# A change to a kernel

A Trainium2 kernel in raw Bass. Each change is traced through the code before it is run; then its result is given, and at the end why.

## The inputs

From the reference program:

~~~python
D_MODEL = 1024
BATCH = 1
SEQ = 512
DEPTH = 1
CHUNK = 64
HEAD_DIM = 64
N_HEADS_FOX = 8
N_HEADS_CHUNK = 8
WIDTH_FOX = N_HEADS_FOX * HEAD_DIM
WIDTH_CHUNK = N_HEADS_CHUNK * HEAD_DIM
LEFT_CHUNKS = 8
BAND_CHUNKS = LEFT_CHUNKS + 1
REL_CLIP = 128
Q_BLOCK = 128
D_FF = 2816
CONV_WIDTH = 3
LN_EPS = 1e-5
N_MOD = 6
PROJ_SIZES = (WIDTH_FOX, WIDTH_FOX, WIDTH_FOX, N_HEADS_FOX,
              WIDTH_CHUNK, WIDTH_CHUNK, WIDTH_CHUNK, D_MODEL, D_MODEL)
PROJ_COLS = sum(PROJ_SIZES)
N_META = 16
EPS = 1e-6
ATT_HEADS = 8
ATT_KV_HEADS = 2
ATT_HEAD_DIM = 64
WINDOW = 128
WINDOW_CHUNKS = WINDOW // CHUNK
GLA_HEADS = 4
GLA_DK = 64
GLA_DV = 128
GLA_GATE_RANK = 16
GLA_GATE_TEMP = 16.0
ATT_Q = ATT_HEADS * ATT_HEAD_DIM
ATT_KV = ATT_KV_HEADS * ATT_HEAD_DIM
GLA_QK = GLA_HEADS * GLA_DK
GLA_V = GLA_HEADS * GLA_DV
SPLITS = (ATT_Q, ATT_KV, ATT_KV, GLA_QK, GLA_QK, GLA_V, GLA_V, GLA_GATE_RANK, D_MODEL, D_MODEL)
_drawn_inputs = setup_inputs
def setup_inputs(seed=0):
    out = dict(first_inputs(seed))
    for name, value in second_inputs(seed + 1).items():
        if name != "x":
            out[name + "_2"] = value
    return out
def setup_inputs(seed=0):
    import zlib
    import numpy as np
    out = dict(_drawn_inputs(seed))
    spreads = {}
    factors = {'rel_bias': 4.532,
     'conv_b': 8.0,
     'b_ada': 5.327,
     'ln1_b': 4.207,
     'ln2_b': 4.463,
     'ffn1_norm_2': 5.965,
     'mix_norm_2': 4.459,
     'gla_gate_b_2': 4.647,
     'gla_out_norm_2': 23.419,
     'att_sinks_2': 64.0,
     'ffn2_norm_2': 21.76}
    for name, (base, spread) in spreads.items():
        noise = np.random.default_rng([zlib.crc32(name.encode()), seed]).standard_normal(out[name].shape)
        drawn = base * np.exp(spread * noise) if base else spread * noise
        out[name] = __import__('jax').numpy.asarray(drawn.astype(out[name].dtype))
    for name, factor in factors.items():
        out[name] = (out[name] * factor).astype(out[name].dtype)
    return out
~~~

## The kernel

This version passes the check below. Parts that the changes do not touch are left out, as marked.

~~~python
from contextlib import ExitStack
import concourse.bass as bass
from concourse import mybir
FP32 = mybir.dt.float32
F32R = mybir.dt.float32r
BF16 = mybir.dt.bfloat16
ACT = mybir.ActivationFunctionType
ALU = mybir.AluOpType
AX = mybir.AxisListType
P = 128
D = 1024
KT = D // P
SEQ = 512
META = 16
TOK = SEQ + META
HALF = TOK // 2
NB = SEQ // P
HEAD = 64
# ... lines 19 to 21 left out
FT = D_FF // P
FH = FT // 2
# ... lines 24 to 58 left out
PRESUMMED = {"in": 0, "out1": 4, "down1": 9, "down3": 15}
TURNS = {"in": 0, "pair": 1, "two": 2}
COLUMNS = {"in": 0, "pair": 3, "two": 12}
# ... lines 62 to 96 left out
        self.c, self.at, self.words, self.held, self.n = chunk, array_index, words, held, n_batches
def plan():
    stages, c, held, seen = {}, 0, [0, 0], {}
# ... lines 100 to 107 left out
class At:
# ... lines 109 to 119 left out
    def odd(self):
        return self.base % 2
def build_program(nc, wts, wfg, wlow, wdown, wada, cond, vecs, xT, metaT, gate_w, band_rel, cf, cb, cw, cs, out):
    st, words = plan()
    n_chunks = len(words)
    with ExitStack() as ctx:
# ... lines 126 to 128 left out
        def sem(name):
            if name not in sems:
                sems[name] = ctx.enter_context(nc.semaphore(name))
            return sems[name]
# ... lines 133 to 142 left out
        with ExitStack() as over:
            SQ = sb("SQ", [P, KT, TOK], FP32, over)
# ... lines 145 to 147 left out
        CF = sb("CF", [P, 3 * P], FP32)
        mod = sb("mod", [P, ADA], FP32)
        mod1 = sb("mod1", [P, ADA], FP32)
        inv_d = sb("inv_d", [P, P], FP32)
# ... lines 152 to 161 left out
        ident, tri = CF[:, 0:P], CF[:, 2 * P:3 * P]
        with ExitStack() as over:
            G_hi = sb("G_hi", [P, FT, TOK], F32R, over)
            G_lo = sb("G_lo", [P, FT, TOK], F32R, over)
        with ExitStack() as over:
            N1 = sb("N1", [P, KT, TOK], FP32, over)
# ... lines 168 to 199 left out
        with ExitStack() as over:
# ... lines 201 to 205 left out
            ST = sb("ST", [P, SEQ], FP32, over)
            BC = sb("BC", [P, 2, KT], FP32, over)
            BS = sb("BS", [P, 4], FP32, over)
            SC = sb("SC", [P, 8 + 4, NB], FP32, over)
# ... lines 210 to 214 left out
            S = sb("S", [P, 2, GLA_CHUNKS, P], FP32, over)
# ... lines 216 to 240 left out
        PS = ctx.enter_context(nc.psum_tensor("PS", [P, 8, 512], FP32))
        w_loaded = [sem("w_loaded0"), sem("w_loaded1")]
        w_hi, w_lo = sem("w_hi"), sem("w_lo")
        w_used = sem("w_used")
# ... lines 245 to 249 left out
        def pview(b, m, tok):
            bank = 4 * b.odd + 2 * m
# ... lines 252 to 298 left out
        C_SQUARE, C_SPREAD, C_DEV1, C_INV1, C_SHIFT, C_VAR2, C_DEV2, C_INV2, C_MEAN, C_CROSS, C_VAR1, C_POWER = range(12)
# ... lines 300 to 303 left out
        def presum():
            return SQ[:, 0, 0:SEQ]
# ... lines 306 to 309 left out
        class Norm:
# ... lines 311 to 313 left out
            def sem(self, what):
                return sem(f"{self.family}_{what}")
# ... lines 316 to 332 left out
            def reach(self, what, value):
                return self.sem(what), value + sum(m.count(what) for m in norms[:self.number] if m.family == self.family)
            def src(self, k):
                return X[:, k, self.at:self.at + self.tok]
            def centred(self, k):
                return N1[:, k, 0:self.tok] if self.center and self.number else self.src(k)
# ... lines 339 to 344 left out
            def spread(self, bank):
                return PS[:, bank:bank + 1, :] if self.tok == SEQ else PS[:, bank:bank + 2, 0:HALF]
# ... lines 347 to 365 left out
        LN_IN, LN_1, LN_MID, LN_2, RMS_1, RMS_MIX, RMS_2, RMS_OUT = norms
        def wait_src(eng, n, k):
            if n.src_ready is None:
                eng.wait_ge(sem(f"x_loaded{k // 2}"), 16)
            elif isinstance(n.src_ready, int):
                eng.wait_ge(*norms[n.src_ready].reach("done", k + 1))
            else:
                eng.wait_ge(sem("residual"), RESIDUAL[n.src_ready] + k + 1)
        def kv_at(m, n):
            bank = 4 + 2 * m + (n - 1) % 2
# ... lines 376 to 399 left out
        def walk_ahead(eng, split, s, n, body, tail):
            after = words[s.c + 2 * n]
# ... lines 402 to 410 left out
        def walk(eng, split, s, n, per, body, after_first=None, ahead=False):
            end = s.c + n * per
            after = words[end] if end < n_chunks else 0
# ... lines 414 to 420 left out
            first = 0
            if ahead:
                chunks_of_round(0, per, s.words[0], True)
                first = 1
            if after_first is not None:
# ... lines 426 to 429 left out
                first = 1
# ... lines 431 to 439 left out
        def _(sp):
# ... lines 441 to 447 left out
            def load_stage(name):
# ... lines 449 to 461 left out
                if name in ("merge1", "merge2"):
                    first = 13 if name == "merge1" else 82
# ... lines 464 to 493 left out
            for part in range(2):
                for k0, k1 in STORES[part]:
                    sp.wait_ge(*RMS_OUT.reach("done", KT * part + k1))
                    sp.dma_start(out[:, k0:k1, out_cols(part)], SQ[:, k0:k1, out_cols(part)]).then_inc(sem("stored"), 16)
            sp.wait_ge(sem("stored"), 16 * (len(STORES[0]) + len(STORES[1])))
        @block.gpsimd
        def _(pool):
# ... lines 501 to 505 left out
            small_load(CB[:, :], cb, "const_loaded")
# ... lines 507 to 514 left out
            small_load(X[:, :, 0:META], metaT, "x_again")
            def low_parts(n, source):
                for k in range(KT):
                    pool.wait_ge(*n.reach("rounded", k + 1))
                    hi = H_hi[:, k, n.at:n.at + n.tok].bitcast(FP32)
# ... lines 520 to 525 stand in the diff
            small_load(CW[:, :], cw, "mix_const_loaded")
            small_load(GW[:, :], gate_w, "mix_const_loaded")
            pool.wait_ge(sem("mix_const_loaded"), 48)
        @block.tensor
        def _(pe):
            def mm(*a, **kw):
                return nc.tensor.matmul(*a, **kw)
            def chunk_ready(c):
                pe.wait_ge(w_lo, (c + 1).n)
            def group_free(s, b):
                sm, v = free_at(s, b)
                if not (isinstance(v, int) and v == 0):
# ... lines 538 to 545 left out
            def feature_tile(outs, slot, off, stride, ks, act_hi, act_lo, start=True, stop=True, ready=None):
                for n, k in enumerate(ks):
                    tile_ready(ready, k)
                    a = off + n * stride
                    wh, wl = W_hi[:, slot, a:a + P], W_lo[:, slot, a:a + P]
                    for m, (w, x) in enumerate(((wh, act_hi), (wh, act_lo), (wl, act_hi))):
                        for o, (t0, tn) in outs:
                            last = mm(o, w, x[:, k, t0:t0 + tn], start=start and n == 0 and m == 0,
                                      stop=stop and n == len(ks) - 1 and m == 2)
                return last
# ... lines 556 to 564 left out
            def outs_of(b, m, tok, at):
                v = pview(b, m, tok)
                return [(v[:, n, 0:tn], (at + t0, tn)) for n, (t0, tn) in enumerate(spans(tok))]
# ... lines 568 to 604 left out
                    statistic(n, 4, n.src, lambda k: wait_src(pe, n, k), n.sem("mean"))
                statistic(n, 6, lambda k: SQ[:, k, 0:n.tok], lambda k: pe.wait_ge(*n.reach("squared", k + 1)), n.sem("variance"))
# ... lines 607 to 736 left out
            def keep_clock(bank, n):
                for _ in range(n):
                    mm(PS[:, bank, 0:P], inv_d[:, :], ident, start=True, stop=True)
            def pair_sums():
# ... lines 741 to 745 left out
                last.then_inc(LN_1.sem("mean"), 1)
                pe.wait_ge(sem("pair_set"), 8)
                for k in range(KT):
# ... lines 749 to 752 left out
                    last = mm(PS[r + 32:r + 64, 3, :], SW[:, k, 1, :], SQ[:, k, 0:SEQ], start=k < 2, stop=k >= KT - 2,
                              skip_group_check=True)
                last.then_inc(LN_1.sem("variance"), 1)
# ... lines 756 to 761 left out
                for bank, col, ready in ((7, C_INV1, 4), (1, C_SHIFT, 5), (3, C_INV2, 9)):
                    pe.wait_ge(sem("norm_column"), COLUMNS["pair"] + ready)
# ... lines 764 to 766 left out
                    last.then_inc(sem("norm_spread"), 1)
                keep_clock(0, 7)
            def pair_up():
                s = st["up1"]
                def tile(k, kt):
                    c, b = At(s.c + k), At(k)
                    for m in range(2):
# ... lines 774 to 776 left out
                        for n, (w, x) in enumerate(((wh, xh), (wh, xl), (wl, xh))):
                            last = mm(PS[:, 4 * b.odd + 2 * m, :], w, x, start=kt == 0 and n == 0, stop=kt == KT - 1 and n == 2)
# ... lines 779 to 782 left out
                for kt in range(KT + PAIR_LAG):
                    if kt < KT:
                        tile_ready(normed(LN_MID), kt)
                        last = tile(0, kt)
                        if kt == KT - 1:
                            last.then_inc(w_used, 1)
                    if kt >= PAIR_LAG:
                        last = tile(1, kt - PAIR_LAG)
                last.then_inc(w_used, 1)
# ... lines 792 to 815 stand in the diff
                    last = nc.tensor.transpose(PS[:, 5, blk * HEAD:(blk + 1) * HEAD], rows[:, blk * P:(blk + 1) * P], ident[0:HEAD, 0:HEAD])
                last.then_inc(sem("norm_turned"), 1)
                keep_clock(bank, waits[1])
                pe.wait_ge(sem("norm_column"), COLUMNS[where] + 3)
                spread(cols).then_inc(sem("norm_spread"), 1)
                keep_clock(bank, waits[2])
            def first_norm():
                n = LN_IN
                for j in range(KT // 2):
                    pe.wait_ge(sem("presummed"), PRESUMMED["in"] + j + 1)
                    last = mm(PS[:, 4, :], inv_d[:, :], N2[:, j, 0:SEQ], start=j == 0, stop=j == KT // 2 - 1)
                last.then_inc(n.sem("mean"), 1)
                column_sums(n, "in", ST_IN, SC_IN)
            def spread(cols):
                for blk in range(NB):
                    last = mm(PS[:, 7, blk * P:(blk + 1) * P], cols[:, C_INV1, blk:blk + 1].to_broadcast([P, P]), ident,
                              start=True, stop=True)
                return last
# ... lines 834 to 837 left out
            def out_seven(part):
                pe.wait_ge(sem("presummed"), PRESUMMED["down3"] + (KT - 2) * (part + 1))
                if part == 0:
                    pe.wait_ge(psum_free[0], st["down3"].held[0] + KT // 2)
                out_sums(part, 0)
            def out_last(part):
                pe.wait_ge(*RMS_OUT.reach("squared", KT + part))
                out_sums(part, KT - 1).then_inc(RMS_OUT.sem("variance"), 1)
            def out_spread(part):
# ... lines 847 to 850 left out
                last.then_inc(sem("norm_spread"), 1)
            def down_last(s):
                def products(part, half, first, n):
                    ks = range(FH * half + first, FH * half + first + n)
                    return feature_tile([(last_bank(part), (SEQ // 2 * part, SEQ // 2))], half, first * P, P, ks, G_hi, G_lo,
                                        start=half == 0 and first == 0, stop=half == 1 and first + n == FH)
# ... lines 857 to 878 left out
                last.then_inc(n.sem("variance"), 1)
# ... lines 880 to 927 left out
            def gla_states(s):
                pe.wait_ge(sem("kl_ready"), 1)
                pe.wait_ge(*free_at(s, At(14)))
                for m in range(2):
                    for n in (0, 1, 3, 5, 7, 2, 4, 6):
                        blk, r = (NB, slice(0, META)) if n == 0 else ((n - 1) // 2, rows_of((n - 1) % 2))
# ... lines 934 to 949 left out
            def gla_out(m):
                bank = 6 - 2 * m
# ... lines 952 to 1013 left out
            def back_project(s, k, ready=None):
# ... lines 1015 to 1033 left out
                elif what == "gv":
                    bank = back_bank(b, 0)
# ... lines 1036 to 1077 left out
            def merge_one(name, branches, outputs_ready):
                s = st[name]
                with pe.Fori(0, 2) as i:
                    for mp in range(2):
                        k = 2 * mp
                        project(s, At(s.c + k, 4, i), At(k, 4, i), SEQ, META,
                                before_second=lambda: pe.wait_ge(psum_free[1], s.held[1]))
# ... lines 1085 to 1094 left out
                        last.then_inc(w_used, 1)
            def project_late(name, n, norm_of, tok, at):
                s = st[name]
# ... lines 1098 to 1103 left out
            def project_all(name, n, tok, at, act_hi=H_hi, act_lo=H_lo, ready=None):
                s = st[name]
                if ready is not None:
                    for k in range(2):
                        project(s, At(s.c + k), At(k), tok, at, act_hi, act_lo, ready=ready if k == 0 else None)
                with pe.Fori(0 if ready is None else 1, n) as i:
                    for k in range(2):
# ... lines 1111 to 1116 stand in the diff
                        for half in range(2):
                            c = At(s.c + 2 * b2 + half, 4 * step, i)
                            chunk_ready(c)
# ... lines 1120 to 1131 stand in the diff
            pe.wait_ge(sem("consts"), 1)
            first_norm()
            first_projections()
            s = st["forget"]
            for half in range(2):
                c = At(s.c + half)
                chunk_ready(c)
                last = feature_tile([(score_bank(1), (META, SEQ))], c.odd, 0, P, range(4 * half, 4 * half + 4),
                                    H_hi, H_lo, start=half == 0, stop=half == 1)
                last.then_inc(w_used, 1)
            s = st["first"]
# ... lines 1143 to 1145 left out
            pe.wait_ge(sem("const_loaded"), 48)
# ... lines 1147 to 1154 left out
            s = st["out1"]
            for k in range(4):
                project(s, At(s.c + k), At(k), SEQ, 0, M_hi, M_lo, ready=merged("merge1") if k == 0 else None)
                if k < 2:
                    pe.wait_ge(sem("pair_set"), 1 + 6 * k)
                    mm(PS[:, 5, k:k + 1], inv_d[:, :], BS[:, k:k + 1], start=True, stop=True).then_inc(sem("pair_bias"), 1)
# ... lines 1161 to 1167 stand in the diff
            def mixed():
                pe.wait_ge(sem("att_olo"), 4)
                pe.wait_ge(sem("og_normed"), GLA_HEADS)
                pe.wait_ge(sem("o2_lo"), 2)
            merge_one("merge2", [(O2A_hi, O2A_lo), (O2G_hi, O2G_lo)], mixed)
            project_all("out2", 2, SEQ, 0, M2_hi, M2_lo, ready=merged("merge2"))
            project_late("up3", FH, RMS_2, SEQ, META)
            down("down3", SEQ, HIDDEN["up3"])
        @block.scalar
        def _(act):
            def activate(*a, **kw):
                return nc.scalar.activation(*a, **kw)
            def split(c, size, free=False):
                act.wait_ge(w_loaded[c.odd], (c.half + 1) * 16)
                if not free and not (c.step == 0 and c.base < 2):
                    act.wait_ge(w_used, (c + -1).n)
                activate(W_hi[:, c.odd, 0:size], W_raw[:, c.odd, 0:size], ACT.Copy).then_inc(w_hi, 1)
            def used(c):
                act.wait_ge(w_used, (c + 1).n)
            def late_tile(n, k):
                wait_src(act, n, k)
                if n is RMS_1 and k == 0:
                    act.wait_ge(sem("x_again"), 32)
                activate(H_hi[:, k, n.at:n.at + n.tok], n.src(k), ACT.Copy, scale=n.gain(k)).then_inc(n.sem("rounded"), 1)
            def late_squares(n, ks):
                for k in ks:
                    wait_src(act, n, k)
                    activate(N1[:, k, 0:n.tok], n.src(k), ACT.Square).then_inc(n.sem("squared"), 1)
            def square_of(k):
                n = RMS_MIX
                wait_src(act, n, k)
                if k == 0:
                    act.wait_ge(sem("hidden_prod"), HIDDEN["up2"] + FH + 1)
                if k >= 4:
                    act.wait_ge(*n.reach("added", k - 3))
                activate(square_tile(k), n.src(k), ACT.Square).then_inc(n.sem("squared"), 1)
# ... lines 1204 to 1211 left out
                        activate(SQ[:, k, 0:n.tok], n.centred(k), ACT.Square).then_inc(n.sem("squared"), 1)
# ... lines 1213 to 1217 left out
                        activate(SQ[:, k, 0:n.tok], n.src(k), ACT.Square).then_inc(n.sem("squared"), 1)
# ... lines 1219 to 1314 left out
            def back_value(s, k, main):
# ... lines 1316 to 1323 left out
                bank = back_bank(b + 1, 0)
# ... lines 1325 to 1422 left out
            def merge_one(name, gate, m_hi):
                s = st[name]
                def body(i, step, k):
# ... lines 1426 to 1439 left out
                    else:
                        act.wait_ge(sem("merged_sum"), rnd + (MERGED[name] + 1))
                        activate(m_hi[:, bass.ds(2 * rnd, 2), :], TC[:, :, 0:SEQ], ACT.Copy).then_inc(sem("merged_hi"), 1)
                walk(act, split, s, 2, 4, body)
            def up_first(name):
                s = st[name]
                def body(i, step, k):
                    c, b = At(s.c + k, step, i), At(k, step, i)
                    if k == 1:
                        act.wait_ge(psum_free[0], i + (s.held[0] + 1))
# ... lines 1450 to 1458 left out
                def hidden(i):
                    act.wait_ge(sem("hidden_prod"), i + 2)
                    activate(G_hi[:, bass.ds(i * 2, 2), 0:SEQ], TC[:, :, 0:SEQ], ACT.Copy).then_inc(sem("hidden_hi"), 1)
                walk_ahead(act, split, s, FH, body, hidden)
            def up_second(name, tok, n, squares_left):
                s = st[name]
# ... lines 1465 to 1468 left out
                def body(i, step, k):
                    if k == 0:
                        act.wait_ge(psum_free[0], i + (s.held[0] + 1))
                        activate(TA[:, :, 0:tok], TA[:, :, 0:tok], ACT.Silu).then_inc(sem("hidden_silu"), 1)
                    else:
# ... lines 1474 to 1485 stand in the diff
                    if k == 0:
                        after_tile(0)
                    elif k >= 2:
                        after_tile(k - 1)
                after_tile(KT - 1)
            def first_norm():
                n = LN_IN
                for k in range(KT):
                    act.wait_ge(*n.reach("centred", k + 1))
                    activate(SQ[:, k, 0:SEQ], n.src(k), ACT.Square).then_inc(n.sem("squared"), 1)
                act.wait_ge(sem("consts"), 1)
                activate(SC_IN[:, C_SHIFT, 0:1], eps_ln[:, :], ACT.Sqrt)
                act.wait_ge(sem("norm_column"), COLUMNS["in"] + 2)
                activate(SC_IN[:, C_DEV1, :], SC_IN[:, C_VAR1, :], ACT.Sqrt, bias=eps_ln[:, :]).then_inc(n.sem("deviation"), 1)
                for two in range(KT // 2):
# ... lines 1501 to 1503 left out
                    for k in (2 * two, 2 * two + 1):
                        act.wait_ge(*n.reach("rounded", first_step(k, "tile")))
                        activate(H_hi[:, k, META:TOK], N2[:, k, 0:SEQ], ACT.Copy).then_inc(n.sem("rounded"), 1)
            def out_norm():
                n = RMS_OUT
                for k in range(KT - 1):
                    wait_src(act, n, k)
                    activate(SQ[:, k, 0:SEQ], n.src(k), ACT.Square).then_inc(n.sem("squared"), 1)
                activate(OUT_FREE, eps_rms[:, :], ACT.Sqrt)
                for part in range(2):
                    wait_src(act, n, KT - 1 + part)
                    activate(SQ[:, KT - 1, out_cols(part)], n.src(KT - 1)[:, out_cols(part)], ACT.Square).then_inc(n.sem("squared"), 1)
                    act.wait_ge(*n.reach("variance", part + 1))
                    two = slice(2 * part, 2 * part + 2)
                    activate(OUT_DEV[:, two], PS[:, two, 0], ACT.Sqrt, bias=eps_rms[:, :]).then_inc(n.sem("deviation"), 1)
            def pair_norm():
                one_, two = LN_1, LN_MID
                for k in range(KT):
                    act.wait_ge(*one_.reach("centred", k + 1))
                    activate(SQ[:, k, 0:SEQ], N1[:, k, 0:SEQ], ACT.Square).then_inc(one_.sem("squared"), 1)
                act.wait_ge(sem("norm_column"), COLUMNS["pair"] + 1)
                activate(SC[:, C_DEV1, :], SC[:, C_VAR1, :], ACT.Sqrt, bias=eps_ln[:, :]).then_inc(one_.sem("deviation"), 1)
                act.wait_ge(sem("norm_column"), COLUMNS["pair"] + 8)
                activate(SC[:, C_DEV2, :], SC[:, C_VAR2, :], ACT.Sqrt, bias=BS[:, 3:4]).then_inc(one_.sem("deviation"), 1)
                for k in range(KT):
                    act.wait_ge(*one_.reach("scaled", 2 * k + 2))
                    activate(H_hi[:, k, META:TOK], N1[:, k, 0:SEQ], ACT.Identity, bias=two.bias(k)).then_inc(two.sem("rounded"), 1)
                    activate(N1[:, k, 0:SEQ], N1[:, k, 0:SEQ], ACT.Identity, bias=two.bias(k)).then_inc(sem("pair_whole"), 1)
                    activate(one_.src(k), N2[:, k, 0:SEQ], ACT.Identity, bias=one_.bias(k))
            def scale_residual(name, n, per):
                s = st[name]
                def body(i, step, k):
                    if k == 0:
                        if name == "out1":
# ... lines 1538 to 1543 stand in the diff
            act.wait_ge(sem("cond_loaded"), 16)
            activate(silu_c[:, :], silu_c[:, :], ACT.Silu).then_inc(sem("silu_c"), 1)
            act.sem_inc(w_hi, 2)
            first_norm()
            act.wait_ge(sem("const_loaded"), 48)
            act.wait_ge(sem("consts"), 3)
            for at in range(0, P, 32):
                ins = activate(PICK[at:at + HEADS, :], ident[0:HEADS, 0:HEADS], ACT.Copy)
            s = st["first"]
# ... lines 1553 to 1557 left out
            activate(W_hi[:, 0, WF:WC], W_raw[:, 0, WF:WC], ACT.Copy).then_inc(sem("v_part"), 1)
# ... lines 1559 to 1568 left out
            for at in (0, HEAD):
                ins = activate(F2[at:at + HEADS, :], F[:, 2, :], ACT.Copy)
            ins.then_inc(sem("fox_decay_hi"), 1)
            weave(front_steps(), front_dense(s))
            act.wait_ge(sem("ada_used"), ADA)
            merge_one("merge1", GA, M_hi)
            scale_residual("out1", 2, 2)
            split(At(st["up1"].c + 1), WC)
# ... lines 1577 to 1583 stand in the diff
                for half in range(2):
                    split(At(s.c + 2 * f + half + 1), words[s.c + 2 * f + half + 1])
                    if f and half == 0:
                        late_tile(RMS_MIX, f - 1)
                        square_of(f - 1)
            late_tile(RMS_MIX, KT - 1)
            split(At(st["back"].c + 1), WC)
            square_of(KT - 1)
            back(st["back"])
            merge_one("merge2", GB, M2_hi)
            s = st["out2"]
# ... lines 1595 to 1604 left out
        def _(dve):
            vector = nc.vector
            def split(c, size):
                dve.wait_ge(w_hi, (c + 1).n)
                vector.tensor_tensor(W_lo[:, c.odd, 0:size], W_raw[:, c.odd, 0:size],
                                     W_hi[:, c.odd, 0:size].bitcast(FP32), ALU.subtract).then_inc(w_lo, 1)
            def used(c):
                dve.wait_ge(w_used, (c + 1).n)
            def late_tile(n, k):
                dve.wait_ge(*n.reach("rounded", k + 1))
                vector.scalar_tensor_tensor(out=H_lo[:, k, n.at:n.at + n.tok], in0=n.src(k), scalar=n.gain(k),
                                            in1=H_hi[:, k, n.at:n.at + n.tok].bitcast(FP32), op0=ALU.mult, op1=ALU.subtract
                                            ).then_inc(n.sem("done"), 1)
# ... lines 1618 to 1655 left out
                                             ALU.subtract).then_inc(n.sem("centred"), 1)
# ... lines 1657 to 1758 left out
            def scaled_pair(s, k, dst, done):
                used(At(s.c + k))
                b, g = BATCH_OF[k], BACK[k][1]
                bank = back_bank(b, 0)
# ... lines 1763 to 1961 left out
            def merge_one(name, m_hi, m_lo):
                s = st[name]
                dve.sem_inc(sem("merged_lo"), 1)
                def body(i, step, k):
# ... lines 1966 to 1978 left out
                    else:
                        dve.wait_ge(psum_free[1 - b.odd], (At(k - 1, step, i).half + s.held[1 - b.odd]) + 1)
                    for m in range(2):
                        for br in range(2):
                            tile = (TA, TB)[br][:, m, 0:SEQ]
                            ins = vector.tensor_tensor(tile, tile, PS[:, 4 * b.odd + 2 * m + br, :], ALU.mult)
                            if m == 1 and br == 1:
                                retire(ins, s, b)
                    dve.wait_ge(psum_free[b.odd], (b.half + s.held[b.odd]) + 1)
                    vector.tensor_tensor(TC[:, :, 0:SEQ], TA[:, :, 0:SEQ], TB[:, :, 0:SEQ], ALU.add
                                         ).then_inc(sem("merged_sum"), 1)
                    dve.wait_ge(sem("merged_hi"), rnd + (MERGED[name] + 1))
                    vector.tensor_tensor(m_lo[:, bass.ds(2 * rnd, 2), :], TC[:, :, 0:SEQ],
                                         m_hi[:, bass.ds(2 * rnd, 2), :].bitcast(FP32), ALU.subtract
                                         ).then_inc(sem("merged_lo"), 1)
                walk(dve, split, s, 2, 4, body)
            def residual_sum(name, tiles_per_batch, gain, tok, at):
# ... lines 1996 to 2001 stand in the diff
                    if name == "down3" and k == 3 and isinstance(i, int):
                        out_norm()
                        return
                    used(At(s.c + k, step, i))
                    if gain is not None and gain != 0.5 and (k == 0 or (tiles_per_batch == 1 and k == 1)):
                        dve.wait_ge(sem(f"{name}_alpha"), i + 1)
                    for m in range(tiles_per_batch):
# ... lines 2009 to 2011 left out
                        if gain is None:
                            ins = vector.tensor_tensor(halves(x, tok), ps, halves(x, tok), ALU.add)
# ... lines 2014 to 2019 left out
                    dve.sem_inc(psum_free[b.odd], 1)
# ... lines 2021 to 2024 left out
            def add_to_presum(i, m):
                if isinstance(i, int) and i == 0:
                    if m == 1:
                        vector.tensor_tensor(presum(), LN_2.src(0), LN_2.src(1), ALU.add).then_inc(sem("presummed"), 1)
                elif not isinstance(i, int):
                    dve.wait_ge(sem("presummed"), i * 2 + (PRESUMMED["down1"] + m - 1))
                    x = X[:, bass.ds(i * 2 + m, 1), META:TOK].rearrange("p o t -> p (o t)")
                    vector.tensor_tensor(presum(), presum(), x, ALU.add).then_inc(sem("presummed"), 1)
                elif m == 0:
                    dve.wait_ge(sem("presummed"), PRESUMMED["down1"] + KT - 3)
                    vector.tensor_tensor(presum(), presum(), LN_2.src(KT - 2), ALU.add).then_inc(sem("presummed"), 1)
            def out_squares(part):
                first, cols = PRESUMMED["down3"] + (KT - 2) * part, out_cols(part)
                for k in range(1, KT - 1):
                    dve.wait_ge(*RMS_OUT.reach("squared", k + 1))
                    if k > 1:
                        dve.wait_ge(sem("presummed"), first + k - 1)
                    vector.tensor_tensor(SQ[:, 0, cols], SQ[:, 0, cols], SQ[:, k, cols], ALU.add).then_inc(sem("presummed"), 1)
            def column_rows(n, rows):
                dve.wait_ge(*n.reach("variance", 1))
                vector.tensor_copy(rows[:, :], PS[0:HEAD, 6, :]).then_inc(sem("norm_rows"), 1)
            def column_total(where, cols):
                dve.wait_ge(sem("norm_turned"), TURNS[where] + 1)
                vector.tensor_copy(cols[:, C_MEAN:C_POWER + 1, :].rearrange("p (h c) b -> p h c b", h=2), turned()
                                   ).then_inc(sem("norm_column"), 1)
                dve.wait_ge(sem("norm_column"), COLUMNS[where] + 1)
                vector.tensor_tensor(cols[:, C_VAR1, :], cols[:, C_VAR1, :], cols[:, C_MEAN, :], ALU.add).then_inc(sem("norm_column"), 1)
# ... lines 2052 to 2066 stand in the diff
                        after_tile(k - 2)
                for k in range(KT - 2, KT):
                    after_tile(k)
            def out_norm():
                n = RMS_OUT
                def last_tile(part):
                    x = n.src(KT - 1)[:, out_cols(part)]
                    vector.scalar_tensor_tensor(out=x, in0=last_bank(part), scalar=0.5, in1=x, op0=ALU.mult, op1=ALU.add
                                                ).then_inc(sem("residual"), 1)
                def inverse(part):
                    two = slice(2 * part, 2 * part + 2)
                    dve.wait_ge(*n.reach("deviation", part + 1))
                    vector.reciprocal(OUT_INV[:, two], OUT_DEV[:, two]).then_inc(n.sem("inverse"), 1)
                def scale(part, k0, k1):
                    dve.wait_ge(sem("norm_spread"), SPREADS["out"] + part + 1)
# ... lines 2082 to 2093 left out
                dve.wait_ge(sem("residual"), RESIDUAL["down3"] + KT)
# ... lines 2095 to 2141 left out
            def pair_norm():
                one_, two = LN_1, LN_MID
                dve.wait_ge(*one_.reach("mean", 1))
                for k in range(KT):
                    vector.tensor_tensor(N1[:, k, 0:SEQ], one_.src(k), PS[:, 1, :], ALU.subtract).then_inc(one_.sem("centred"), 1)
# ... lines 2147 to 2151 left out
                    ins.then_inc(sem("norm_column"), 1)
                    dve.wait_ge(sem("norm_column"), COLUMNS["pair"] + n)
# ... lines 2154 to 2168 left out
                vector.reciprocal(c(C_INV2), c(C_DEV2)).then_inc(sem("norm_column"), 1)
                for k in range(KT):
                    if k == 0:
                        dve.wait_ge(sem("norm_spread"), SPREADS["pair"] + 1)
# ... lines 2173 to 2175 left out
                        dve.wait_ge(sem("norm_spread"), SPREADS["pair"] + 2)
# ... lines 2177 to 2180 left out
                        dve.wait_ge(sem("norm_spread"), SPREADS["pair"] + 3)
# ... lines 2182 to 2260 left out
                    vector.tensor_tensor(n.src(k), n.src(k), PS[:, 4, :], ALU.subtract).then_inc(n.sem("centred"), 1)
# ... lines 2262 to 2269 left out
                dve.wait_ge(sem("const_loaded"), 48)
                first_modulation(0)
                dve.wait_ge(sem("norm_spread"), SPREADS["in"] + 1)
# ... lines 2273 to 2292 left out
            vector.memset(inv_d[:, :], 1.0 / D).then_inc(sem("consts"), 1)
# ... lines 2294 to 2302 left out
            dve.wait_ge(w_used, 1)
# ... lines 2304 to 2314 left out
            vector.tensor_tensor(F[:, 0, :], F[:, 0, :], F[:, 1, :], ALU.subtract).then_inc(sem("gate_logsig"), 1)
            dve.wait_ge(sem("gate_logsig"), 1)
            vector.tensor_tensor_scan(F[:, 2, :], one[0:HEADS, :].to_broadcast([HEADS, SEQ]), F[:, 0, :], 0.0,
                                      ALU.mult, ALU.subtract).then_inc(sem("fox_scan"), 1)
            dve.wait_ge(sem("fox_decay_hi"), 1)
            for at in (0, HEAD):
                vector.tensor_tensor(F2[at + 32:at + 32 + HEADS, :], F[:, 2, :], F2[0:HEADS, :].bitcast(FP32), ALU.subtract
# ... lines 2322 to 2324 left out
            dve.wait_ge(sem("mod_rest"), 1)
            merge_one("merge1", M_hi, M_lo)
            pair_residual()
            pair_norm()
# ... lines 2329 to 2335 stand in the diff
                b = At(f)
                for half in range(2):
                    split(At(s.c + 2 * f + half + 1), words[s.c + 2 * f + half + 1])
                used(At(s.c + 2 * f + 1))
                x = halves(X[:, f, :], TOK)
                vector.scalar_tensor_tensor(out=x, in0=pview(b, 0, TOK), scalar=0.5, in1=x, op0=ALU.mult, op1=ALU.add
                                            ).then_inc(sem("residual"), 1)
                dve.wait_ge(sem("residual"), RESIDUAL["down2"] + f + 1)
                dve.sem_inc(psum_free[f % 2], 1)
                late_tile(RMS_MIX, f)
                if f >= 2:
                    add_square(f - 1)
            split(At(st["back"].c + 1), WC)
# ... lines 2349 to 2352 left out
            for k in range(4):
                split(At(s.c + k + 1), words[s.c + k + 1])
                used(At(s.c + k))
                for t in (2 * k, 2 * k + 1):
                    x = X[:, t, META:TOK]
                    vector.tensor_tensor(x, PS[:, 4 * (k % 2) + 2 * (t % 2), :], x, ALU.add).then_inc(sem("residual"), 1)
# ... lines 2359 to 2364 left out
def kernel(**inputs):
# ... lines 2366 to 2406 left out
    ident = np.eye(P, dtype=np.float32)
# ... lines 2408 to 2413 left out
    reach = (kpos // CHUNK <= qpos // CHUNK) & (kpos // CHUNK >= qpos // CHUNK - 2)
# ... lines 2415 to 2449 left out
~~~

## The check

Each version is built for the chip and then run in the instruction-level simulator with its race detector on. The run must end, and the outputs must be finite and agree with the reference within bounds. A version can fail by a data race, a semaphore race, a deadlock, NaN or inf, wrong values, a read of memory that it has not written, or a refusal by the build. The simulator fills memory that was never written with NaN and refuses most reads of bytes that still belong to an earlier tile.

## Change 1, to the kernel above

~~~diff
--- before.py
+++ after.py
@@ -520,6 +520,15 @@
                     pool.wait_ge(sem("pair_whole"), k + 1)
                     nc.gpsimd.tensor_tensor(H_lo[:, k, n.at:n.at + n.tok], source(k), hi, ALU.subtract).then_inc(n.sem("done"), 1)
             low_parts(LN_MID, lambda k: N1[:, k, 0:SEQ])
+            for k in range(1, KT - 1):
+                pool.wait_ge(*LN_2.reach("squared", k + 1))
+                if k > 1:
+                    pool.wait_ge(sem("seven_added"), k - 1)
+                nc.gpsimd.tensor_tensor(SQ[:, 0, 0:SEQ], SQ[:, 0, 0:SEQ], SQ[:, k, 0:SEQ], ALU.add).then_inc(sem("seven_added"), 1)
+            pool.wait_ge(sem("rest_row"), 1)
+            for k in range(1, KT):
+                pool.wait_ge(*LN_2.reach("centred", k + 1))
+                nc.gpsimd.tensor_tensor(LN_2.centred(k), LN_2.centred(k), ST[:, :], ALU.subtract).then_inc(sem("seven_added"), 1)
             pool.wait_ge(w_used, st["back"].c)
             pool.wait_ge(sem("hidden_lo"), 2 * FH)
             small_load(RESET[:, :], cs, "mix_const_loaded")
@@ -792,24 +801,39 @@
                 with pe.Fori(1, FH) as i:
                     for k in range(2):
                         project(s, At(s.c + k, 2, i), At(k, 2, i), SEQ, META)
-            def column_norm(n, after):
+            def token_sums(bank, tile, start, stop):
+                for blk in range(NB):
+                    last = mm(PS[:, bank, blk:blk + 1], tile[:, blk * P:(blk + 1) * P], inv_d[:, 0:1], start=start, stop=stop,
+                              skip_group_check=True)
+                return last
+            def seven_mean():
                 pe.wait_ge(sem("presummed"), PRESUMMED["down1"] + KT - 2)
-                mm(PS[:, 1, :], inv_d[:, :], presum(), start=True, stop=False)
-                wait_src(pe, n, KT - 1)
-                last = mm(PS[:, 1, :], inv_d[:, :], n.src(KT - 1), start=False, stop=True)
-                last.then_inc(n.sem("mean"), 1)
+                mm(PS[:, 1, :], inv_d[:, :], presum(), start=True, stop=True).then_inc(LN_2.sem("mean"), 1)
+            def shifted_norm(n, after):
+                pe.wait_ge(sem("seven_added"), KT - 2)
+                token_sums(5, SQ[:, 0, 0:SEQ], True, False)
+                pe.wait_ge(*n.reach("centred", KT))
+                token_sums(6, N1[:, KT - 1, 0:SEQ], True, True).then_inc(sem("rest_sums"), 1)
                 for g in range(2):
                     pe.wait_ge(psum_free[g], after[g])
-                column_sums(n, "two", ST[0:HEAD, :], SC)
+                pe.wait_ge(*n.reach("squared", KT))
+                token_sums(5, SQ[:, KT - 1, 0:SEQ], False, True).then_inc(n.sem("variance"), 1)
+                pe.wait_ge(sem("rest_column"), 1)
+                for blk in range(NB):
+                    last = mm(PS[:, 3, blk * P:(blk + 1) * P], SC[:, C_MEAN, blk:blk + 1].to_broadcast([P, P]), ident,
+                              start=True, stop=True)
+                last.then_inc(sem("rest_sums"), 1)
+                pe.wait_ge(sem("norm_column"), COLUMNS["two"] + 2)
+                spread(SC).then_inc(sem("norm_spread"), 1)
+                keep_clock(0, 12)
             def column_sums(n, where, rows, cols):
                 for k in range(KT):
                     pe.wait_ge(*n.reach("squared", k + 1))
                     r = 32 * (k % 2)
                     last = mm(PS[r:r + 32, 6, :], inv_d[:, 0:32], SQ[:, k, 0:SEQ], start=k < 2, stop=k >= KT - 2, skip_group_check=True)
                 last.then_inc(n.sem("variance"), 1)
-                bank, waits = {"in": (3, (3, 6, 5)), "two": (0, (2, 2, 12))}[where]
-                if where == "in":
-                    pe.wait_ge(sem("const_loaded"), 48)
+                bank, waits = 3, (3, 6, 5)
+                pe.wait_ge(sem("const_loaded"), 48)
                 keep_clock(bank, waits[0])
                 pe.wait_ge(sem("norm_rows"), TURNS[where] + 1)
                 for blk in range(NB):
@@ -1111,6 +1135,14 @@
                         project(s, At(s.c + k, 2, i), At(k, 2, i), tok, at, act_hi, act_lo)
             def down(name, tok, held):
                 s = st[name]
+                def last_half(b, c):
+                    def products(first, n):
+                        return feature_tile(outs_of(b, 0, tok, 0), c.odd, first * P, P, range(first, first + n), G_hi, G_lo,
+                                            start=first == 0, stop=False)
+                    products(0, 5)
+                    seven_mean()
+                    products(5, KT - 5).then_inc(sem("rest_sums"), 1)
+                    products(KT, FH - KT).then_inc(w_used, 1)
                 def tiles(i, step, n):
                     for b2 in range(n):
                         b = At(b2, 2 * step, i)
@@ -1120,12 +1152,17 @@
                             if half == 0:
                                 group_free(s, b)
                             pe.wait_ge(sem("hidden_lo"), held + ((FH - 1) // 2 + 1 if half == 0 else FH))
+                            if name == "down1" and isinstance(i, int) and b2 == 1 and half == 0:
+                                last_half(b, c)
+                                continue
                             ks = range(FH * half, FH * half + FH)
                             feature_tile(outs_of(b, 0, tok, 0), c.odd, 0, P, ks, G_hi, G_lo,
                                          start=half == 0, stop=half == 1).then_inc(w_used, 1)
-                whole = KT // 2 - (name == "down3")
+                whole = KT // 2 - (name != "down2")
                 with pe.Fori(0, whole) as i:
                     tiles(i, 1, 2)
+                if name == "down1":
+                    tiles(whole, 1, 2)
                 if name == "down3":
                     tiles(whole, 1, 1)
                     down_last(s)
@@ -1161,7 +1198,7 @@
             pair_sums()
             pair_up()
             down("down1", SEQ, HIDDEN["up1"])
-            column_norm(LN_2, st["up2"].held)
+            shifted_norm(LN_2, st["up2"].held)
             project_late("up2", FH, RMS_1, TOK, 0)
             down("down2", TOK, HIDDEN["up2"])
             back(st["back"])
@@ -1474,12 +1511,16 @@
                         act.wait_ge(sem("hidden_prod"), i + (HIDDEN[name] + 2))
                         activate(G_hi[:, bass.ds(i * 2, 2), 0:tok], TC[:, :, 0:tok], ACT.Copy).then_inc(sem("hidden_hi"), 1)
                 walk(act, split, s, FH, 2, body, root)
-            def column_norm(n, after_tile):
-                for k in range(KT):
+            def shifted_squares(n, ks):
+                for k in ks:
                     act.wait_ge(*n.reach("centred", k + 1))
                     activate(SQ[:, k, 0:SEQ], n.centred(k), ACT.Square).then_inc(n.sem("squared"), 1)
-                act.wait_ge(sem("norm_column"), COLUMNS["two"] + 2)
+            def shifted_norm(n, after_tile):
+                shifted_squares(n, (KT - 1,))
+                act.wait_ge(sem("norm_column"), COLUMNS["two"] + 1)
                 activate(SC[:, C_DEV1, :], SC[:, C_VAR1, :], ACT.Sqrt, bias=eps_ln[:, :]).then_inc(n.sem("deviation"), 1)
+                act.wait_ge(sem("rest_sums"), 3)
+                activate(ST[:, :], PS[:, 3, :], ACT.Copy).then_inc(sem("rest_row"), 1)
                 for k in range(KT):
                     act.wait_ge(*n.reach("scaled", k + 1))
                     activate(n.src(k), N2[:, k, 0:SEQ], ACT.Identity, bias=n.bias(k)).then_inc(n.sem("done"), 1)
@@ -1538,6 +1579,8 @@
                             act.wait_ge(sem("x_again"), 32)
                         activate(X[:, bass.ds(i * (KT // n), KT // n), META:TOK], X[:, bass.ds(i * (KT // n), KT // n), META:TOK],
                                  ACT.Copy, scale=ALPHA).then_inc(sem(f"{name}_alpha"), 1)
+                    if name == "down1" and isinstance(i, int) and i == n - 1 and k == 2:
+                        shifted_squares(LN_2, range(KT - 1))
                 walk(act, split, s, n, per, body, ahead=name == "down1")
             def only_split(name, n, per):
                 walk(act, split, st[name], n, per, lambda i, step, k: None)
@@ -1577,7 +1620,7 @@
             pair_norm()
             up_first("up1")
             scale_residual("down1", 4, 4)
-            column_norm(LN_2, lambda k: late_tile(RMS_1, k))
+            shifted_norm(LN_2, lambda k: late_tile(RMS_1, k))
             up_second("up2", TOK, RMS_1, range(KT))
             s = st["down2"]
             for f in range(KT):
@@ -1996,6 +2039,10 @@
                 s = st[name]
                 n, per = (2, 2) if tiles_per_batch == 2 else (4, 4)
                 def body(i, step, k):
+                    if name == "down1" and isinstance(i, int) and i == n - 1 and k == 2:
+                        dve.wait_ge(*LN_2.reach("mean", 1))
+                        dve.wait_ge(sem("rest_sums"), 1)
+                        shifted_tiles(LN_2, range(KT - 1))
                     if tiles_per_batch == 1 and k % 2 == 0:
                         return
                     b = At(k if tiles_per_batch == 2 else k // 2, 2, i)
@@ -2052,15 +2099,27 @@
             def column_inverse(n, cols):
                 dve.wait_ge(*n.reach("deviation", 1))
                 vector.reciprocal(cols[:, C_INV1, :], cols[:, C_DEV1, :]).then_inc(sem("norm_column"), 1)
-            def column_norm(n, after_tile):
-                dve.wait_ge(*n.reach("mean", 1))
-                for k in range(KT):
-                    vector.tensor_tensor(n.centred(k), n.src(k), PS[:, 1, :], ALU.subtract).then_inc(n.sem("centred"), 1)
-                column_rows(n, ST[0:HEAD, :])
-                column_total("two", SC)
+            def shifted_tiles(n, ks):
+                for k in ks:
+                    vector.scalar_tensor_tensor(out=n.centred(k), in0=PS[:, 1, :], scalar=-KT / (KT - 1.0), in1=n.src(k),
+                                                op0=ALU.mult, op1=ALU.add).then_inc(n.sem("centred"), 1)
+            def shifted_norm(n, after_tile):
+                shifted_tiles(n, (KT - 1,))
+                dve.wait_ge(sem("rest_sums"), 2)
+                vector.tensor_copy(SC[:, C_MEAN, :], PS[:, 6, 0:NB]).then_inc(sem("rest_column"), 1)
+                dve.wait_ge(sem("rest_column"), 1)
+                vector.tensor_tensor(SC[:, C_SQUARE, :], SC[:, C_MEAN, :], SC[:, C_MEAN, :], ALU.mult).then_inc(sem("rest_column"), 1)
+                dve.wait_ge(sem("rest_column"), 2)
+                dve.wait_ge(*n.reach("variance", 1))
+                vector.tensor_tensor(SC[:, C_VAR1, :], PS[:, 5, 0:NB], SC[:, C_SQUARE, :], ALU.subtract).then_inc(sem("norm_column"), 1)
                 column_inverse(n, SC)
+                dve.wait_ge(sem("rest_sums"), 3)
+                vector.tensor_tensor(n.centred(0), n.centred(0), PS[:, 3, :], ALU.subtract).then_inc(sem("rest_column"), 1)
+                dve.wait_ge(sem("rest_column"), 3)
                 dve.wait_ge(sem("norm_spread"), SPREADS["two"] + 1)
                 for k in range(KT):
+                    if k:
+                        dve.wait_ge(sem("seven_added"), KT - 2 + k)
                     vector.scalar_tensor_tensor(out=N2[:, k, 0:SEQ], in0=n.centred(k), scalar=n.gain(k), in1=PS[:, 7, :],
                                                 op0=ALU.mult, op1=ALU.mult).then_inc(n.sem("scaled"), 1)
                     if k >= 2:
@@ -2329,7 +2388,7 @@
             dve.wait_ge(sem("merged_lo"), 5)
             up_first("up1")
             residual_sum("down1", 1, "g2", SEQ, META)
-            column_norm(LN_2, lambda k: late_tile(RMS_1, k))
+            shifted_norm(LN_2, lambda k: late_tile(RMS_1, k))
             up_second("up2", TOK, RMS_1)
             s = st["down2"]
             for f in range(KT):
~~~

### Trace

1. The hunks, in order.
 - Pool: adds `SQ[:, k]` into `SQ[:, 0]` for k=1..6 (`seven_added` 1..6), then subtracts `ST` from `N1` tiles 1..7 after `rest_row` (`seven_added` 7..13).
 - PE: `column_norm` becomes `token_sums`, `seven_mean` and `shifted_norm`, on banks 1, 5, 6, 3, 7 and 0. `column_sums` loses its "two" case.
 - PE `down`: for "down1" the last round is peeled, and tile 7 half 0 is cut into 5+3+3 products around `seven_mean`.
 - ACT: squares for tiles 0..6 move into round 3, k==2; tile 7, the Sqrt and a copy of bank 3 to `ST` follow.
 - DVE: shifted tiles 0..6 move to the same place; the columns come from banks 5 and 6. The call sites are renamed.

2. Does the peeled `down1` cover the same products? `whole = 4 - 1 = 3`, the Fori runs i=0..2, then `tiles(3, 1, 2)` runs tiles 6 and 7. `last_half` covers ks 0..4, 5..7, 8..10 at offsets 0, 5P, 8P. Only `first == 0` starts, none stops, and half 1 continues with `start=False`, `stop=True`. `w_used` rises once. The bank is 4 for the odd batch; `seven_mean` writes bank 1, so its start cannot clear bank 4's bits. This closes.

3. Does `seven_mean` get its count? It waits for 9+6=15. DVE gives one at i=0, two each at i=1 and i=2, and one at i=3, m==0: six above 9, which is 15. Tile 6 belongs to k=1, before the new block at k==2. DVE then waits for `mean` and `rest_sums` 1. PE reaches both with chunk 14, which was split before that body if `walk` splits ahead, as the calls `split(At(... + half + 1))` do elsewhere. The lines of `walk` for this are left out. Nothing printed shows a cycle: PE's half 0 needs no result of tile 7.

4. Can `SQ[:, 0]` be overwritten while it holds the presum? PE reads `presum()` and increments `mean`; DVE waits for it before `centred` 1; ACT waits for `centred` before squaring into tile 0. Pool then waits for `squared` k+1, and each add after the first waits for `seven_added` k-1. At k=1 `squared` 2 also covers tile 0, and at k=6 the wait is 5. PE waits for 6. This is ordered, and Pool operands are all SBUF.

5. Who orders `N1`, `ST` and the columns? DVE writes `N1[7]` and increments `centred` 8; PE sums it into bank 6 (`rest_sums` 2) and DVE copies to `C_MEAN` (`rest_column` 1). PE spreads it to bank 3 (`rest_sums` 3), ACT copies to `ST` (`rest_row` 1), and only then Pool subtracts from tiles 1..7. ACT's squares precede that copy on its FIFO queue. DVE handles tile 0, waits `rest_column` 3, and for k waits `6 + k`, matching Pool's 7..13. `norm_column` gives 12+1 at VAR1 and 12+2 at the inverse, which are the values ACT and PE wait for. The semaphores close.

6. Are the banks free at the new writes? Banks 5 and 6 are written before the `psum_free` waits. `down1` uses `4 * b.odd + 2 * m` with m=0 and 512 tokens, so banks 0 and 4. Bank 6 belonged to `up1`, whose DVE reads precede the `down1` reads on DVE's FIFO. `centred` 8 comes after those. `seven_added` 6 likewise places bank 5 after the pair stage. `keep_clock(0, 12)` follows both `psum_free` waits.

7. Do two engines meet in bank 3? After `rest_sums` 3, ACT runs `activate(ST[:, :], PS[:, 3, :], ACT.Copy)` and DVE runs `tensor_tensor(n.centred(0), n.centred(0), PS[:, 3, :], ...)`. ACT starts its copy right after the Sqrt that raises `deviation`; DVE needs only a 4-column reciprocal after that same signal. No wait orders the two reads, and 512 columns make an overlap likely. The Trainium skill's PSUM page counts simultaneous ScalarE and VectorE reads of one bank and quadrant as a collision with wrong data. Whether the simulator's detector reports a pair of reads is not shown. This remains a real hazard on the chip and a possible earlier failure here.

8. Is the algebra right? Tiles 0..6 sum to 7·128=896 elements. Bank 1 holds that sum / 1024; times 8/7 it is their mean, as `-KT / (KT - 1.0)` says. The shifted values of seven tiles sum to zero, so the remaining mean is tile 7's sum / 1024, and the variance is all eight squares / 1024 less its square. Bank 5 must therefore hold the seven-tile sum plus tile 7's.

9. Does bank 5 accumulate them? `token_sums(5, SQ[:, 0, 0:SEQ], True, False)` issues four matmuls, each with `start=True`, into `PS[:, 5, blk:blk + 1]`, blk=0..3. Each has M=128, so it writes all four quadrants. By the Trainium skill on PSUM, a starting matmul clears written-bits over the whole 2 KiB bank on those quadrants, then sets its own column.
 - blk 0: column 0 set.
 - blk 1: column 0 cleared, column 1 set.
 - blk 2: column 1 cleared, column 2 set.
 - blk 3: column 2 cleared, only column 3 set.
 The data of all four stay.

10. Then `token_sums(5, SQ[:, KT - 1, 0:SEQ], False, True)` writes with `start=False`. Columns 0, 1 and 2 have clear bits, so they are overwritten by tile 7's sum alone. Column 3 is added correctly. Could something set the bits between? The matmuls between go to bank 6, `down1`'s last products to bank 4, and no VectorE write changes bits. Nothing does. `skip_group_check=True` only silences a check of groups; it does not restore bits. Bank 6 is unaffected, since it never accumulates.

11. What follows? For tokens 0..383 the variance is about one eighth of its value less a small square. It stays non-negative: with s the sum of 128 values, the squares / 1024 are at least s²/(128·1024), above s²/1024². The Sqrt is finite and the inverse is near 2.8 times too large. `N2` scaled by it becomes `n.src(k)` for the residual stream, so `X` for three of four blocks is wrong into `down2`, the attention and the output. A later RMS norm cannot cancel it, because `n.bias(k)` and the branch outputs do not scale with it.

12. Weighing: the bit clearing in bank 5 is certain on every schedule and gives finite wrong values. The shared read of bank 3 could be met sooner if the detector counts reads against reads. Orders, counts and products otherwise close. The forecast is wrong values from the LN_2 variance of the first three token blocks.

Verdict before the run: it gives wrong values (chance of passing: 6 in 100).

### Result

The version failed with a data race.

~~~text
PsumBankConflict: PSUM bank conflict (core 0): Activation READ(PS) and the earlier DVE READ(PS) both use PSUM bank 3, partitions 0-31, and nothing orders them: the earlier instruction is DVE instruction #645 and engine Activation is only synchronized with DVE instructions through #643.
Prior Instruction I-9540 : DVE TensorTensor wait:S[rest_sums]>=3 out=[dt.float32@N1_set:[[4224, 128], [1, 512]]] in=[dt.float32@N1_set:[[4224, 128], [1, 512]], dt.float32@PS_set+1536:[[4096, 128], [1, 512]]] op=AluOpType.subtract  update:S[rest_column]++1
Current Instruction I-7532 : ACT Activation wait:S[rest_sums]>=3 out=[dt.float32@ST_set:[[512, 128], [1, 512]]] in=[dt.float32@PS_set+1536:[[4096, 128], [1, 512]], 0, 1, 0] func=ActivationFunctionType.Copy  update:S[rest_row]++1
Prior Instruction Traceback:
  File 
~~~

## Trying a fix

Step 7 found it: the message's DVE `TensorTensor` (#645) and ACT `Copy` both wait only for `rest_sums` 3 and read bank 3. DVE should read `ST` after `rest_row` 1. Steps 9 and 10's lost bits in bank 5 also need one starting matmul per bank.

~~~diff
--- before.py
+++ after.py
@@ -804,5 +804,5 @@
             def token_sums(bank, tile, start, stop):
                 for blk in range(NB):
-                    last = mm(PS[:, bank, blk:blk + 1], tile[:, blk * P:(blk + 1) * P], inv_d[:, 0:1], start=start, stop=stop,
+                    last = mm(PS[:, bank, blk:blk + 1], tile[:, blk * P:(blk + 1) * P], inv_d[:, 0:1], start=start and blk == 0, stop=stop,
                               skip_group_check=True)
                 return last
@@ -2114,6 +2114,6 @@
                 vector.tensor_tensor(SC[:, C_VAR1, :], PS[:, 5, 0:NB], SC[:, C_SQUARE, :], ALU.subtract).then_inc(sem("norm_column"), 1)
                 column_inverse(n, SC)
-                dve.wait_ge(sem("rest_sums"), 3)
-                vector.tensor_tensor(n.centred(0), n.centred(0), PS[:, 3, :], ALU.subtract).then_inc(sem("rest_column"), 1)
+                dve.wait_ge(sem("rest_row"), 1)
+                vector.tensor_tensor(n.centred(0), n.centred(0), ST[:, :], ALU.subtract).then_inc(sem("rest_column"), 1)
                 dve.wait_ge(sem("rest_column"), 3)
                 dve.wait_ge(sem("norm_spread"), SPREADS["two"] + 1)
~~~

ACT becomes the only reader of bank 3, and `rest_row` orders DVE's `ST` read after the copy; Pool and DVE then only share SBUF reads. `rest_row` adds no cycle, since ACT's copy needs nothing from that DVE line. In banks 5 and 6 block 0 clears the bits, blocks 1 to 3 overwrite, and in bank 5 tile 7 then adds in all four columns. Left-out users of `ST` or the banks remain the main risk. Chance of passing: 82 in 100.

The patched version passed the check.

The patched version passed, which confirms that the bank 3 conflict is gone. It was not run on a chip. Reading `ST` after `rest_row` cures the fault. Making ACT wait for `rest_column` 3 before its copy would also order the two reads. The `blk == 0` hunk was not run alone, so the need for it rests on the written-bit rule.

## Why change 1 failed

The deciding rule is on the Trainium skill's PSUM page and in the message: two engines in one bank and quadrant must be ordered, reads against reads included. Before the change, ACT read no PSUM in `column_norm`. DVE alone read banks 1 and 7 there, so a wait on PE was enough.

A chip is exposed too: the page reports error 1004 and wrong data for overlapping reads by these two engines. Both reads become ready close together, each 512 columns long, so an overlap is likely; not run on a chip.

The second fault, which no run reported, follows from the same page: a starting matmul clears the written-bits of its whole bank on the quadrants it writes. The old `column_sums` started twice in bank 6, but for rows 0-31 and rows 32-63, which are different quadrants. The new sums share all four quadrants.

The trace in hindsight. The forecast failed in step 12, on evidence that step 7 had found. Step 7 left open whether "the simulator's detector reports a pair of reads", and step 12 ranked "The shared read of bank 3 could be met sooner" below the wrong values. The check runs with its race detector on, and the cited page names reads against reads as a collision. No wait in the code orders the pair on any schedule, and it is met before outputs are compared, so it should have ranked first.

Steps 9 and 10 reach a result that stands by the skill page's bit rule. Step 10 errs in one detail: it puts `down1`'s last products between the two bank 5 sums, but PE calls `shifted_norm` only after `down`, so only the bank 6 sums lie between. The patched version starts only block 0 and so does not have that fault. The wrong values themselves were never seen in a run: the conflict stopped the failing version first, and the patched version mended both faults together.

To carry over. When a change lets two engines access the same quadrant of one PSUM bank, even by reads alone, check that waits order the two accesses with each other, not only each reader with the matmul. An unordered pair there ranks as a data race, ahead of any wrong values found later in the same code.
